# Two-layer trunk of sparse attention, mLSTM, MLP and gated embedding blocks

A Trainium2 kernel in Tile, and a series of changes to it. Each change is traced through the code, then its result is given.

The methods of `Trunk` emit nothing on the chip; each call such as `nc.vector.tensor_tensor` records an `Op` in `Plan`, and `add` derives its predecessors in `op.after` from overlapping views, each buffer's first write and the `chain` and `hold` settings. `schedule` then simulates the five engines: an op is pushed once all its predecessors have ended and the lag after them has passed, each idle engine takes the ready op of highest rank that fits `ROOMS` and `CAPS`, and each new `Buf` whose room is in `ROOMS` pops a place from that room's list in `free`. A place returns to that list only by an event pushed when the buffer's last user has ended. `issue` replays `self.order`, giving every placed buffer the tag `f"{b.room}{b.place}"` with `bufs=1`. NoSync edges from `behind` keep each engine in the planned sequence and chain the first writers of each place, while the semaphores come from tracked accesses.

## The inputs

The reference program's inputs, by name, type and shape:

~~~text
x: float32 [1, 512, 1024]
p: float32 [2, 1, 512, 256]
positions: int32 [1, 512]
g_mix: float32 [2, 1024]
w_in: float32 [2, 1024, 2640]
g_cq: float32 [2, 256]
w_q_up: float32 [2, 256, 512]
w_iq_up: float32 [2, 256, 512]
g_qn: float32 [2, 64]
g_kn: float32 [2, 64]
g_ik: float32 [2, 64]
conv_w: float32 [2, 4, 1024]
conv_b: float32 [2, 1024]
i_bias: float32 [2, 4]
f_bias: float32 [2, 4]
g_mh: float32 [2, 4, 128]
w_out: float32 [2, 1024, 1024]
g_mlp: float32 [2, 1024]
w_ff1: float32 [2, 1024, 4096]
w_ff2: float32 [2, 4096, 1024]
g_ple: float32 [2, 1024]
w_ple_gate: float32 [2, 1024, 1024]
b_ple_gate: float32 [2, 1024]
w_ple: float32 [2, 256, 1024]
~~~

## The kernel

This version passes the check below. Parts that the changes do not touch are left out, as marked.

~~~python
import heapq
import numpy as np
import concourse.bass as bass
import concourse.tile as tile
from concourse import bacc, mybir
from concourse.bass_utils import run_bass_kernel_spmd
F32 = mybir.dt.float32
F32R = mybir.dt.float32r
I32 = mybir.dt.int32
AF = mybir.ActivationFunctionType
ALU = mybir.AluOpType
AX = mybir.AxisListType
L = 2
S = 512
D = 1024
KD = D // 128
NTB = S // 128
EPS = 1e-6
TOPK = 128
NEG = -3.0e38
TAKEN = -3.4e38
IDX_SCALE = (8 ** -0.5) * (64 ** -0.5)
NFF = 4
GA = 336
INV_FREQ = (1.0, 0.1939227432012558, 0.03760603070259094, 0.007292664609849453, 0.0014142135623842478,
            0.00027424818836152554, 5.3182957344688475e-05, 1.0313385246263351e-05)
C_MIX, C_MLP, C_PLE, C_BPLE, C_CQ, C_CB, C_CW, C_MH, NCF = 0, 8, 16, 24, 32, 34, 42, 74, 78
T_K, T_Q, T_I, T_F, NCT = 0, 192, 256, 260, 264
W_CQ, W_UP, W_QK, W_V, W_O, W_OUT, W_FF1, W_FF2, W_PLE, W_GATE, NW = 0, 2, 4, 12, 16, 20, 28, 60, 92, 94, 102
MARGIN = {"s": 10}
URGENT = {"cq": 60, "keys": 60, "index": 60, "queries": 20, "gates": 20, "values": 10, "conv": 10, "pw": -50,
          "attention": 20, "mlstm": 5}
class View:
    def __init__(self, buf, steps, index, p):
        self.buf, self.steps, self.index, self.p = buf, steps, index, p
    @property
    def shape(self):
        return (self.p[1] - self.p[0],) + self.index.shape
    def _with(self, step, index, p=None):
        return View(self.buf, self.steps + (step,), index, p or self.p)
    def __getitem__(self, key):
        key = key if isinstance(key, tuple) else (key,)
        lo, hi, _ = key[0].indices(self.p[1] - self.p[0])
        return self._with(("get", key), self.index[key[1:]], (self.p[0] + lo, self.p[0] + hi))
    def bitcast(self, dtype):
        return self._with(("bitcast", dtype), self.index)
    def unsqueeze(self, axis):
        return self._with(("unsqueeze", axis), np.expand_dims(self.index, axis - 1))
    def broadcast_to(self, shape):
        return self._with(("broadcast_to", shape), np.broadcast_to(self.index, shape[1:]))
    def split(self, inner):
        return self._with(("rearrange", "p (a b) -> p a b", inner), self.index.reshape(-1, inner))
    def flat(self):
        return self._with(("rearrange", "p a b -> p (a b)", None), self.index.reshape(-1))
    def real(self):
        ap = self.buf.tile
        for step in self.steps:
            if step[0] == "get":
                ap = ap[step[1]]
            elif step[0] == "rearrange":
                ap = ap.rearrange(step[1]) if step[2] is None else ap.rearrange(step[1], b=step[2])
            else:
                ap = getattr(ap, step[0])(step[1])
        return ap
class Buf:
    def __init__(self, kind, shape, dtype, name):
        self.kind, self.shape, self.dtype, self.name = kind, shape, dtype, name
        self.room = kind.split(".")[0]
        self.tile = self.place = None
        self.wrote, self.read = [], []
        self.users = 0
        index = np.arange(int(np.prod(shape[1:]))).reshape(shape[1:])
        self.view = View(self, (), index, (0, shape[0]))
class Op:
    __slots__ = ("n", "forms", "writes", "reads", "after", "before", "rank", "ready", "left", "new", "start", "form",
                 "end", "label", "stage", "begin")
class Engine:
    def __init__(self, plan, name):
        self.plan, self.name = plan, name
    def __getattr__(self, method):
        return lambda *a, **k: self.plan.add([(self.name, method, a, k)])
class Plan:
    ENGINES = ("vector", "scalar", "gpsimd", "tensor", "sync")
    HOP = 200.0
    def __init__(self, rooms, caps):
        self.ops, self.rooms, self.caps = [], rooms, caps
        for e in self.ENGINES:
            setattr(self, e, Engine(self, e))
        self.chain, self.tail, self.hold = None, {}, None
        self.bufs = 0
        self.label, self.stage = None, 0
    def buf(self, kind, shape, dtype):
        self.bufs += 1
        return Buf(kind, list(shape), dtype, f"{kind.replace('.', '_')}_{self.bufs}").view
    def add(self, forms):
        op = Op()
        op.n, op.forms, op.after, op.before, op.new = len(self.ops), forms, {}, [], []
        op.label, op.stage = self.label, self.stage
        engine, method, args, kw = forms[0]
        writes = [kw["out"]] if "out" in kw else [args[0]]
        if kw.get("accum_out") is not None:
            writes.append(kw["accum_out"])
        reads = [v for v in list(args if "out" in kw else args[1:]) + [v for k, v in kw.items()
                                                                      if k not in ("out", "accum_out")]]
        op.writes = [v for v in writes if isinstance(v, View)]
        op.reads = [v for v in reads if isinstance(v, View)]
        for v, w in [(v, False) for v in op.reads] + [(v, True) for v in op.writes]:
            b = v.buf
            whole = b.room == "ps"
            lo, hi = (0, 1 << 30) if whole else (int(v.index.min()), int(v.index.max()))
            if not b.wrote:
                assert w, (b.name, method)
                op.new.append(b)
                b.first = op
            elif b.first is not op:
                op.after[b.first.n] = True
            def hit(x):
                return lo <= x[2] and x[1] <= hi and (whole or (v.p[0] < x[3][1] and x[3][0] < v.p[1]))
            def covered(x):
                return x[0] is not op and lo <= x[1] and x[2] <= hi and v.p[0] <= x[3][0] and x[3][1] <= v.p[1]
            for x in b.wrote + (b.read if w else []):
                if x[0] is not op and hit(x):
                    op.after[x[0].n] = True
            me = (op, lo, hi, v.p)
            if w:
                b.wrote = [x for x in b.wrote if not covered(x)] + [me]
                b.read = [x for x in b.read if not covered(x)]
            else:
                b.read.append(me)
        for b in {id(v.buf): v.buf for v in op.reads + op.writes}.values():
            b.users += 1
        if self.chain and engine == "tensor":
            if self.chain in self.tail:
                op.after[self.tail[self.chain]] = True
            self.tail[self.chain] = op.n
        if self.hold is not None:
            op.after[self.hold.n] = True
        self.ops.append(op)
        return op
    @staticmethod
    def cost(form):
        engine, method, args, kw = form
        out = kw["out"] if "out" in kw else args[0]
        views = [v for v in list(args) + list(kw.values()) if isinstance(v, View)]
        if engine == "sync":
            v = out if isinstance(out, View) else views[0]
            return 60.0 + v.index.size * v.shape[0] * 4 / 357.0
        n = max(v.index.size for v in views if v is not kw.get("accum_out"))
        columns = [v for v in views if v.index.size == 1 and n > 1]
        inputs = [v for v in views if v is not out and v.index.size > 1]
        bank = any(v.buf.room == "ps" for v in views)
        if engine == "tensor":
            single = (args[1] if len(args) > 1 else kw["lhsT"]).buf.dtype == F32R
            n = out.index.size
            if method == "transpose":
                return 56.0 if single else 109.0
            return max(107.0, n / 2.4 + 3) if single else max(214.0, n / 0.6 + 3)
        if engine == "scalar":
            return (51 if bank else 93) + n * 0.834 + 93 * len([v for v in columns if v is not out]) \
                + (0 if "accum_out" in kw and kw["accum_out"] is not None else 0)
        if engine == "gpsimd":
            return 100 + n * {"tensor_tensor": 2.25, "memset": 0.5, "affine_select": 1.0}.get(method, 1.4)
        if method == "reciprocal":
            return 69 + 6.25 * n
        if method == "tensor_tensor_scan":
            return 69 + 2.08 * n
        if method in ("tensor_copy", "tensor_scalar") and not bank and "accum_out" not in kw:
            return 69 + n * 0.52 + (61 if columns else 0)
        return 69 + n * 1.042 + (61 if columns and method == "scalar_tensor_tensor" else 0)
    def lag(self, a, b):
        ea, eb = a.forms[0][0], b.forms[0][0]
        if ea == "sync":
            return 2000.0
        return 0.0 if ea == eb else self.HOP
    def schedule(self):
        ops = self.ops
        for op in ops:
            for a in op.after:
                ops[a].before.append(op.n)
        for op in reversed(ops):
            c = min(self.cost(f) for f in op.forms)
            op.rank = c + max((ops[b].rank + self.lag(op, ops[b]) for b in op.before), default=0.0)
            op.left, op.ready, op.start = len(op.after), 0.0, None
        for op in ops:
            op.rank += 1000.0 * URGENT.get(op.label, 0) - 1e7 * op.stage
        free = {k: list(range(n)) for k, n in self.rooms.items()}
        held = dict.fromkeys(self.caps, 0)
        queues = {e: {} for e in self.ENGINES}
        busy = dict.fromkeys(self.ENGINES, False)
        events, now, done = [], 0.0, 0
        live = {}
        def push(op):
            key = tuple(sorted(b.kind for b in op.new))
            for e in {f[0] for f in op.forms}:
                heapq.heappush(queues[e].setdefault(key, []), (-op.rank, op.n))
        def fits(op, relaxed=False):
            need = {}
            for b in op.new:
                need[b.room] = need.get(b.room, 0) + 1
            for k, n in need.items():
                if k not in free:
                    continue
                if len(free[k]) < n + (0 if relaxed else MARGIN.get(op.new[0].kind, 0)):
                    return False
            for b in op.new:
                for group, (kinds, cap) in self.caps.items():
                    if b.kind in kinds and held[group] >= cap:
                        return False
            return True
        for op in ops:
            if not op.left:
                push(op)
        order = []
        while done < len(ops):
            moved, relaxed = True, False
            while moved or not (events or relaxed):
                relaxed = not moved
                moved = False
                for e in self.ENGINES:
                    if busy[e]:
                        continue
                    best = None
                    for key, q in queues[e].items():
                        while q and ops[q[0][1]].start is not None:
                            heapq.heappop(q)
                        if q and (best is None or q[0] < best[0]):
                            op = ops[q[0][1]]
                            if fits(op, relaxed):
                                best = (q[0], q)
                    if best is None:
                        continue
                    op = ops[heapq.heappop(best[1])[1]]
                    op.form = next(f for f in op.forms if f[0] == e)
                    op.start = op.begin = now
                    for b in op.new:
                        live[b.name] = (b, op.label, round(now / 1000))
                        if b.room in free:
                            b.place = free[b.room].pop(0)
                        for group, (kinds, cap) in self.caps.items():
                            if b.kind in kinds:
                                held[group] += 1
                    busy[e] = True
                    order.append(op)
                    op.end = now + self.cost(op.form)
                    heapq.heappush(events, (op.end, 0, op.n, e))
                    moved = True
                    if relaxed:
                        break
            if not events:
                stuck = [(o.n, o.label, [b.kind for b in o.new]) for e in self.ENGINES for q in queues[e].values()
                         for _, i in q[:3] for o in (ops[i],) if o.start is None]
                self.live = live
                self.stuck = []
                raise RuntimeError(f"no place: {done} of {len(ops)} {stuck[:20]} { {k: len(v) for k, v in free.items()} } {held}")
            now, what, n, e = heapq.heappop(events)
            op = ops[n]
            if what == 0:
                busy[e] = False
                done += 1
                for b in op.before:
                    o = ops[b]
                    o.ready = max(o.ready, now + (self.HOP if self.lag(op, o) and e != "sync" else self.lag(op, o)))
                    o.left -= 1
                    if not o.left:
                        if o.ready <= now:
                            push(o)
                        else:
                            heapq.heappush(events, (o.ready, 1, o.n, None))
                for b in {id(v.buf): v.buf for v in op.reads + op.writes}.values():
                    b.users -= 1
                    if not b.users:
                        heapq.heappush(events, (now + self.HOP, 2, n, b.name))
                        self.gone[b.name] = b
            elif what == 1:
                push(op)
            else:
                b = self.gone.pop(e)
                live.pop(b.name)
                if b.room in free:
                    free[b.room].append(b.place)
                for group, (kinds, cap) in self.caps.items():
                    if b.kind in kinds:
                        held[group] -= 1
        self.order, self.span = order, now
    gone = {}
    def issue(self, nc, tc, pools):
        def value(x):
            return x.real() if isinstance(x, View) else x
        def behind(ins, other):
            tc.add_manual_dep(ins, other.name, mybir.DependencyInfo(mybir.DependencyClass.NoSync,
                                                                    mybir.DependencyReason.DATA), reason="order")
        last, first = {}, {}
        for op in self.order:
            for b in op.new:
                tag = b.name if b.place is None else f"{b.room}{b.place}"
                b.tile = pools[b.room].tile(b.shape, b.dtype, name=b.name, tag=tag, bufs=1)
            e, method, args, kw = op.form
            ins = getattr(getattr(nc, e), method)(*[value(x) for x in args], **{k: value(x) for k, x in kw.items()}).ins
            op.start = ins
            if e in last:
                behind(ins, last[e])
            last[e] = ins
            for b in op.new:
                if b.place is not None:
                    if (b.room, b.place) in first:
                        behind(ins, first[b.room, b.place])
                    first[b.room, b.place] = ins
class Trunk:
    def __init__(self, plan, ap):
        self.nc, self.ap = plan, ap
        self.pw = {}
    def slot(self, shape, dtype=F32, tag="s"):
        return self.nc.buf(tag, shape, dtype)
    def tiny(self, shape, dtype=F32, tag="tiny"):
        if int(np.prod(shape[1:])) > 16:
            tag = "wide"
        return self.nc.buf(tag, shape, dtype)
    def keep(self, shape, dtype=F32):
        return self.nc.buf("const", shape, dtype)
    def psum(self, kind, shape=(128, 512), dtype=F32):
        return self.nc.buf("ps." + kind, shape, dtype)
    def setup(self):
        nc = self.nc
        self.ident = self.keep([128, 128], F32)
        nc.gpsimd.memset(self.ident, 0.0)
        nc.gpsimd.affine_select(out=self.ident, in_=self.ident, pattern=[[-1, 128]], compare_op=ALU.not_equal, fill=1.0,
                                base=0, channel_multiplier=1)
        self.identr = self.keep([128, 128], F32R)
        nc.vector.tensor_copy(self.identr, self.ident)
        self.ones = self.keep([128, 128], F32)
        nc.gpsimd.memset(self.ones, 1.0)
        self.triu = self.keep([128, 128], F32)
        nc.gpsimd.affine_select(out=self.triu, in_=self.ones, pattern=[[1, 128]], compare_op=ALU.is_ge,
                                fill=0.0, base=0, channel_multiplier=-1)
        self.cmask = self.keep([128, 128], F32)
        nc.gpsimd.memset(self.cmask, 0.0)
        nc.gpsimd.affine_select(out=self.cmask, in_=self.cmask, pattern=[[-1, 128]], compare_op=ALU.is_ge,
                                fill=-1e30, base=0, channel_multiplier=1)
        self.negsel = self.keep([4, 4, 128], F32)
        nc.gpsimd.memset(self.negsel, 0.0)
        nc.gpsimd.affine_select(out=self.negsel, in_=self.negsel, pattern=[[-1, 4], [0, 128]],
                                compare_op=ALU.not_equal, fill=-1.0, base=0, channel_multiplier=1)
        self.cf, self.ct = [], []
        for l in range(L):
            f = self.keep([128, NCF], F32)
            nc.sync.dma_start(f, self.ap["cf"][l])
            t = self.keep([128, NCT], F32)
            nc.sync.dma_start(t, self.ap["ct"][l])
            b = self.keep([128, KD], F32)
            nc.vector.tensor_scalar(b, f[:, C_BPLE:C_BPLE + KD], 0.5, None, op0=ALU.mult)
# ... lines 351 to 355 left out
    def rope_tables(self):
        nc, v = self.nc, self.nc.vector
        pos = self.keep([128, NTB], I32)
        nc.sync.dma_start(pos, self.ap["pos"])
        posf = self.keep([128, NTB], F32)
        v.tensor_copy(posf, pos)
        self.cc = self.keep([128, NTB, 16], F32)
        self.sn = self.keep([128, NTB, 16], F32)
        def t(dtype=F32):
            return self.tiny([128, NTB, 8], dtype)
        ang = t()
        for i, inv in enumerate(INV_FREQ):
# ... lines 368 to 373 left out
        for bits in (6, 15, 24, None):
            piece = float(np.float32(rest)) if bits is None else float(np.floor(rest * 2.0 ** bits) / 2.0 ** bits)
            rest -= piece
            r2 = t()
# ... lines 378 to 384 left out
        for i in range(1, 18):
            fact.append(fact[-1] * i)
        def horner(first):
            p = t()
            terms = [(-1.0) ** j / fact[2 * j + first] for j in range(1, 8)]
            v.tensor_scalar(p, u, terms[-1], None, op0=ALU.mult)
            for c in terms[-2::-1]:
                v.scalar_tensor_tensor(p, p, c, u, op0=ALU.add, op1=ALU.mult)
            return p
# ... lines 394 to 403 left out
    def weight(self, ap, cols=1024, pool=False):
        nc = self.nc
        raw = self.slot([128, cols], F32, "raw")
        nc.sync.dma_start(raw, ap)
        hi, lo = self.slot([128, cols], F32R, "hi"), self.slot([128, cols], F32R, "lo")
        nc.scalar.activation(hi, raw, AF.Copy)
        args = ((lo, raw, hi.bitcast(F32)), {"op": ALU.subtract})
        nc.add([(e, "tensor_tensor") + args for e in (("vector", "gpsimd") if pool else ("vector",))])
        return hi, lo
    def wtile(self, l, i, pool=False):
        return self.weight(self.ap["ws"][l, i], pool=pool)
    def rsqrt(self, v, shape):
        nc = self.nc
        y, t, t2 = self.tiny(shape), self.tiny(shape), self.tiny(shape)
        nc.vector.tensor_scalar(y.bitcast(I32), v.bitcast(I32), -0.5, float(0x5F3759DF), op0=ALU.mult, op1=ALU.add)
        for _ in range(3):
            nc.vector.scalar_tensor_tensor(t, y, -0.5, y, op0=ALU.mult, op1=ALU.mult)
            nc.vector.tensor_tensor(t2, t, v, op=ALU.mult)
            nc.vector.scalar_tensor_tensor(y, t2, 1.5, y, op0=ALU.add, op1=ALU.mult)
        return y
    def split_block(self, src, gain, hi, lo):
        nc = self.nc
        nc.scalar.activation(hi, src, AF.Copy, scale=gain)
        nc.vector.scalar_tensor_tensor(lo, src, gain, hi.bitcast(F32), op0=ALU.mult, op1=ALU.subtract)
    def prep(self, l, gcol):
# ... lines 429 to 431 left out
        for k in range(KD):
# ... lines 433 to 436 left out
            nc.scalar.activation(sq, self.h[k], AF.Square)
            if acc is None:
                acc = sq
            else:
                nacc = self.slot([128, S])
                nc.gpsimd.tensor_tensor(nacc, acc, sq, op=ALU.add)
                acc = nacc
        return xs, acc
    def token_r(self, acc, dim):
        nc = self.nc
        ps = self.psum("tr")
        for tb in range(NTB):
            nc.tensor.matmul(ps[:, tb:tb + 1], acc[:, tb * 128:(tb + 1) * 128], self.ones[:, 0:1],
                             start=True, stop=True)
        v = self.tiny([128, NTB])
        nc.vector.tensor_scalar(v, ps[:, 0:NTB], 1.0 / dim, EPS, op0=ALU.mult, op1=ALU.add)
        return self.rsqrt(v, [128, NTB])
    def spread(self, r):
        nc = self.nc
        d4 = self.slot([128, NTB, 128])
        nc.vector.tensor_tensor(d4, self.ident.unsqueeze(1).broadcast_to([128, NTB, 128]),
                                r.unsqueeze(2).broadcast_to([128, NTB, 128]), op=ALU.mult)
        ps = self.psum("tr")
        nc.tensor.matmul(ps, self.ones, d4.flat(), start=True, stop=True)
        rbc = self.slot([128, S])
        nc.scalar.activation(rbc, ps, AF.Copy)
        return rbc
    def mm3(self, out, w, x, first, last):
        nc = self.nc
        head = nc.tensor.matmul(out, w[0], x[0], start=first, stop=False)
        nc.tensor.matmul(out, w[0], x[1], start=False, stop=False)
        return head, nc.tensor.matmul(out, w[1], x[0], start=False, stop=last)
    def token_step(self, o, w, cols, x, k, per, tb, first, last):
        nc = self.nc
        c = slice((k % per) * cols, (k % per + 1) * cols)
        t = slice(tb * 128, (tb + 1) * 128)
        head = nc.tensor.matmul(o, x[0][:, t], w[0][:, c], start=first, stop=False)
        nc.tensor.matmul(o, x[0][:, t], w[1][:, c], start=False, stop=False)
        return head, nc.tensor.matmul(o, x[1][:, t], w[0][:, c], start=False, stop=last)
    def rope(self, x, heads, blocks=range(NTB)):
        nc = self.nc
        for tb in blocks:
            u, w = self.slot([128, heads, 16], tag="s.u"), self.slot([128, heads, 16], tag="s.w")
            def b(tab, lo, hi):
                return tab[:, tb, lo:hi].unsqueeze(1).broadcast_to([128, heads, hi - lo])
            y = x[tb]
            nc.vector.tensor_tensor(u, y[:, :, 0:16], b(self.cc, 0, 16), op=ALU.mult)
            nc.vector.tensor_tensor(w[:, :, 0:8], y[:, :, 8:16], b(self.sn, 0, 8), op=ALU.mult)
            nc.vector.tensor_tensor(w[:, :, 8:16], y[:, :, 0:8], b(self.sn, 8, 16), op=ALU.mult)
            nc.vector.tensor_tensor(y[:, :, 0:16], u, w, op=ALU.add)
# ... lines 487 to 504 left out
    def stack(self, y, tb, outs):
        nc = self.nc
        for h0 in range(0, 8, 4):
            yh = y[:, h0:h0 + 4]
            sp = self.slot([128, 4, 2, 64], F32R, "s.sp")
            nc.scalar.activation(sp[:, :, 0, :], yh, AF.Copy)
            nc.vector.tensor_tensor(sp[:, :, 1, :], yh, sp[:, :, 0, :].bitcast(F32), op=ALU.subtract)
            ps = self.psum("tr", (128, 4, 128), F32R)
            for h in range(4):
                nc.tensor.transpose(ps[:, h], sp[:, h].flat(), self.identr)
            for h in range(4):
                self.evac(1, outs[h0 + h][:, tb * 128:(tb + 1) * 128], ps[:, h].bitcast(F32))
    def evac(self, act, o, i):
        if act:
            self.nc.scalar.activation(o, i, AF.Copy)
        else:
            self.nc.vector.tensor_copy(o, i)
# ... lines 522 to 537 left out
    def blocks(self, ws, xs):
        pss = [self.psum("proj") for _ in ws]
        steps = [(i, k) for i in range(len(ws)) for k in range(KD - 1)] + [(i, KD - 1) for i in range(len(ws))]
        for i, k in steps:
            c = slice(k * 128, (k + 1) * 128)
            self.mm3(pss[i], (ws[i][0][:, c], ws[i][1][:, c]), xs[k], k == 0, k == KD - 1)
        return pss
    def mix(self, l):
# ... lines 546 to 594 left out
        def up(tb, w):
            ps = self.psum("up")
            for k in range(2):
                self.token_step(ps, w, 512, cs[k], k, 2, tb, k == 0, k == 1)
            q = self.slot([128, 8, 64])
            nc.scalar.activation(q.flat(), ps, AF.Copy, scale=rc[:, tb:tb + 1])
            return q
# ... lines 602 to 610 left out
        for qb in range(1, NTB):
            W = 128 * (qb + 1)
# ... lines 613 to 644 left out
        def g4():
            return self.tiny([128, NTB, 4])
        def bias4(col):
            return ct[:, col:col + 4].unsqueeze(1).broadcast_to([128, NTB, 4])
# ... lines 649 to 747 left out
        for qb in range(NTB):
            W = 128 * (qb + 1)
            nm, sm = self.tiny([128, 8]), self.tiny([128, 8])
            po = self.psum("po")
            for h in range(8):
# ... lines 753 to 773 left out
                for sb in range(qb + 1):
                    nc.tensor.matmul(po[:, h * 64:(h + 1) * 64], et[:, sb * 128:(sb + 1) * 128],
                                     at[:, sb, 192 + g * 64:256 + g * 64], start=sb == 0, stop=sb == qb)
            rs = self.tiny([128, 8])
            nc.vector.reciprocal(rs, sm)
            o = self.slot([128, 8, 64])
# ... lines 780 to 783 left out
        for f in range(4):
            pt = self.psum("tr", (128, NTB, 128))
            for tb in range(NTB):
                nc.tensor.transpose(pt[:, tb], att[tb][:, 2 * f:2 * f + 2].flat(), self.ident)
            hi, lo = self.slot([128, S], F32R), self.slot([128, S], F32R)
            nc.scalar.activation(hi, pt.flat(), AF.Copy)
            nc.vector.tensor_tensor(lo, pt.flat(), hi.bitcast(F32), op=ALU.subtract)
            cat_att.append((hi, lo))
        nc.label = "mlstm"
        cat = []
        for h in range(4):
            pn = self.psum("tr")
            nc.tensor.matmul(pn, self.negsel[:, h], mrow, start=True, stop=True)
            nmx = self.slot([128, S], tag="s.nmx")
            nc.scalar.activation(nmx, pn, AF.Copy)
            ptile = []
            for sb in range(NTB):
                N = S - 128 * sb
                t = slice(sb * 128, S)
                d = self.slot([128, S], tag="s.d")
                nc.scalar.activation(d[:, 0:N], nmx[:, t], AF.Exp, bias=a[:, sb, h:h + 1])
                nc.gpsimd.affine_select(out=d[:, 0:128], in_=d[:, 0:128], pattern=[[1, 128]], compare_op=ALU.is_ge,
                                        fill=0.0, base=0, channel_multiplier=-1)
                ps = self.psum("sc")
                nc.chain = "ml"
                nc.tensor.matmul(ps[:, 0:N], mqk[4 + h][:, sb * 128:(sb + 1) * 128], mqk[h][:, t], start=True, stop=True)
                nc.vector.scalar_tensor_tensor(d[:, 0:N], ps[:, 0:N], 0.25 * 128 ** -0.5, d[:, 0:N],
                                               op0=ALU.mult, op1=ALU.mult)
                ptile.append(d)
            pnum = [self.psum("pn"), self.psum("pn")]
            def where(tb):
                return pnum[tb // 3][:, (tb % 3) * 129:(tb % 3) * 129 + 129]
            w, ss, da = self.tiny([128, NTB]), self.tiny([128, NTB]), self.tiny([128, NTB])
            nc.chain = "mlv"
            for tb in range(NTB):
                for sb in range(tb + 1):
                    c = (tb - sb) * 128
                    nc.tensor.matmul(where(tb), ptile[sb][:, c:c + 128], vx[:, sb, h], start=sb == 0, stop=sb == tb)
            nc.chain = None
            for tb in range(NTB):
# ... lines 824 to 826 left out
            nc.scalar.activation(da[:, 3:4], where(3)[:, 128:129], AF.Abs)
            nc.vector.tensor_tensor(w, da, emt[:, :, h], op=ALU.max)
            rw, vv, v2 = self.tiny([128, NTB]), self.tiny([128, NTB]), self.tiny([128, NTB])
            nc.vector.reciprocal(rw, w)
            nc.vector.tensor_tensor(vv, rw, rw, op=ALU.mult)
            nc.vector.scalar_tensor_tensor(v2, ss, 1.0 / 128, vv, op0=ALU.mult, op1=ALU.mult)
            nc.vector.tensor_scalar(v2, v2, EPS, None, op0=ALU.add)
            rr = self.rsqrt(v2, [128, NTB])
            cm = self.tiny([128, NTB])
            nc.vector.tensor_tensor(cm, rr, rw, op=ALU.mult)
            hn = self.slot([128, NTB, 128], tag="s.hn")
# ... lines 838 to 844 left out
            for tb in range(NTB):
                nc.tensor.transpose(pt[:, tb], hg[:, tb], self.ident)
            hi, lo = self.slot([128, S], F32R), self.slot([128, S], F32R)
            self.split_block(pt.flat(), hmh[:, h:h + 1], hi, lo)
            cat.append((hi, lo))
        nc.label = "out"
        nc.chain = "out"
        cat += cat_att
# ... lines 853 to 860 left out
    def mlp(self, l):
        nc = self.nc
        nc.stage = 3 * l + 1
        nc.label = "mlp"
        xs, acc = self.prep(l, C_MLP)
        nc.chain = "mlp"
        fs, state = {}, {}
        def act(i, ps):
            if "r" not in state:
                state["r"] = self.spread(self.token_r(acc, D))
            v = self.slot([128, S], tag="s.v")
            nc.vector.scalar_tensor_tensor(v, ps, 0.0, state["r"], op0=ALU.max, op1=ALU.mult)
            hi, lo = self.slot([128, S], F32R), self.slot([128, S], F32R)
            nc.scalar.activation(hi, v, AF.Square)
            sq = self.slot([128, S], tag="s.vv")
            nc.add([(e, "tensor_tensor", (sq, v, v), {"op": ALU.mult}) for e in ("vector", "gpsimd")])
            nc.vector.tensor_tensor(lo, sq, hi.bitcast(F32), op=ALU.subtract)
            fs[i] = (hi, lo)
        def ff1(i, n=1):
            for j, ps in enumerate(self.blocks([self.wtile(l, W_FF1 + i + j) for j in range(n)], xs)):
                act(i + j, ps)
        def ff2(c):
            for n in range(KD):
                ps, = self.blocks([self.wtile(l, W_FF2 + KD * c + n)], [fs[KD * c + k] for k in range(KD)])
                nc.vector.tensor_tensor(self.h[n], self.h[n], ps, op=ALU.add)
        ff1(0, 3)
        for i in range(3, KD + 1):
            ff1(i)
        for c in range(NFF):
            ff2(c)
            for i in range(KD * (c + 1) + 1, min(KD * (c + 2) + 1, KD * NFF)):
                ff1(i)
        nc.chain = None
    def ple(self, l):
        nc = self.nc
        nc.stage = 3 * l + 2
        nc.label = "ple"
        hb = self.cf[l][1]
        xs, acc = self.prep(l, C_PLE)
        nc.chain = "mlp"
        rbc = None
        for n0, cnt in ((0, 3), (3, 1), (4, 1), (5, 1), (6, 1), (7, 1)):
            for j, ps in enumerate(self.blocks([self.wtile(l, W_GATE + n0 + j) for j in range(cnt)], xs)):
                n = n0 + j
                if rbc is None:
                    rbc = self.spread(self.token_r(acc, D))
                t = self.slot([128, S])
                nc.vector.tensor_tensor(t, ps, rbc, op=ALU.mult)
                th = self.slot([128, S])
                nc.scalar.activation(th, t, AF.Tanh, scale=0.5, bias=hb[:, n:n + 1])
                z = self.slot([128, S])
                nc.vector.scalar_tensor_tensor(z, th, 1.0, self.pw[l][n], op0=ALU.add, op1=ALU.mult)
                nc.vector.tensor_tensor(self.h[n], self.h[n], z, op=ALU.add)
                if l == L - 1:
                    nc.sync.dma_start(self.ap["out"][n], self.h[n])
        nc.chain = None
    def run(self):
        nc = self.nc
        self.h = []
        for k in range(KD):
            t = self.keep([128, S])
            nc.sync.dma_start(t, self.ap["xt"][k])
            self.h.append(t)
        self.setup()
        for l in range(L):
            self.mix(l)
            self.mlp(l)
            self.ple(l)
ROOMS = {"s": 60, "raw": 3, "hi": 4, "lo": 4, "at": 1, "vx": 1, "tiny": 48, "wide": 16, "m8": 4, "ps": 8}
CAPS = {"long": (("ps.proj", "ps.po", "ps.pn"), 6), "short": (("ps.sc", "ps.tr", "ps.up"), 4)}
CAPS.update((k, ((k,), n)) for k, n in {
    "ps.proj": 4, "ps.po": 1, "ps.pn": 2, "ps.sc": 3, "ps.tr": 2, "ps.up": 2, "s.e": 4, "s.et": 3, "s.t": 2, "s.th": 2,
    "s.d": 8, "s.nmx": 2, "s.junk": 2, "s.hn": 2, "s.sq": 3, "s.u": 2, "s.w": 2, "s.kh": 2, "s.kl": 2, "s.sp": 3,
    "s.v": 3, "s.vv": 3, "s.idx": 3}.items())
def build(nc, ap):
    plan = Plan(ROOMS, CAPS)
    Trunk(plan, ap).run()
    plan.schedule()
    with tile.TileContext(nc) as tc:
        with tc.tile_pool(name="sb", bufs=1) as sb, \
                tc.tile_pool(name="ps", bufs=1, space=bass.MemoryType.PSUM) as ps:
            plan.issue(nc, tc, {k: ps if k == "ps" else sb for k in list(ROOMS) + ["const"]})
    return plan
def col_blocks(w):
    l, k, n = w.shape
    return w.reshape(l, k // 128, 128, n // 128, 128).transpose(0, 3, 2, 1, 4).reshape(l, n // 128, 128, k)
def row_pairs(w):
    l, k, n = w.shape
    return w.reshape(l, k // 256, 2, 128, n).transpose(0, 1, 3, 2, 4).reshape(l, k // 256, 128, 2 * n)
def columns(v):
    l = v.shape[0]
    return v.reshape(l, -1, 128).transpose(0, 2, 1)
def layout(A):
# ... lines 954 to 974 left out
    }
    return {k: np.ascontiguousarray(v) for k, v in arrays.items()}
def kernel(x, p, positions, g_mix, w_in, g_cq, w_q_up, w_iq_up, g_qn, g_kn, g_ik, conv_w, conv_b, i_bias, f_bias,
           g_mh, w_out, g_mlp, w_ff1, w_ff2, g_ple, w_ple_gate, b_ple_gate, w_ple):
    arrays = layout({k: np.asarray(v) for k, v in locals().items()})
    nc = bacc.Bacc("TRN2", target_bir_lowering=False, num_devices=1)
    ap = {k: nc.dram_tensor(k, list(v.shape), mybir.dt.from_np(v.dtype), kind="ExternalInput").ap()
          for k, v in arrays.items()}
    ap["out"] = nc.dram_tensor("out", [KD, 128, S], F32, kind="ExternalOutput").ap()
    build(nc, ap)
    nc.finalize()
    res = run_bass_kernel_spmd(nc, [arrays], core_ids=[0]).results[0]["out"]
    return np.ascontiguousarray(np.asarray(res).reshape(D, S).T).reshape(1, S, D)
~~~

## The check

Each version is built for the chip and then run in the instruction-level simulator with its race detector on. The run must end, and the outputs must be finite and agree with the reference within bounds. A version can fail by a data race (a PSUM bank conflict among them), a semaphore race, a deadlock, NaN or inf, wrong values, a read of memory that it has not written, or a refusal by the build. The simulator fills memory that was never written with NaN and refuses most reads of bytes that still belong to an earlier tile. Tile gives a tile its slot at its first write; tiles of one tag take their slots in the order in which the code first writes them, while other ready work may be reordered; a deadlock over slots is found when the kernel is built.

## Change 1, to the kernel above

This one passes the check and is taken as given; a later change starts from it.

~~~diff
--- before.py
+++ after.py
@@ -167,11 +167,15 @@
         if method in ("tensor_copy", "tensor_scalar") and not bank and "accum_out" not in kw:
             return 69 + n * 0.52 + (61 if columns else 0)
         return 69 + n * 1.042 + (61 if columns and method == "scalar_tensor_tensor" else 0)
-    def lag(self, a, b):
-        ea, eb = a.forms[0][0], b.forms[0][0]
-        if ea == "sync":
-            return 2000.0
-        return 0.0 if ea == eb else self.HOP
+    @staticmethod
+    def lag(a, b):
+        if a == b:
+            return {"vector": 110.0, "scalar": 60.0, "gpsimd": 100.0}.get(a, 0.0)
+        if b == "sync":
+            return 1220.0
+        if a == "sync":
+            return 900.0
+        return 320.0 if b == "tensor" else 200.0 if a == "tensor" else 150.0
     def schedule(self):
         ops = self.ops
         for op in ops:
@@ -179,7 +183,8 @@
                 ops[a].before.append(op.n)
         for op in reversed(ops):
             c = min(self.cost(f) for f in op.forms)
-            op.rank = c + max((ops[b].rank + self.lag(op, ops[b]) for b in op.before), default=0.0)
+            op.rank = c + max((ops[b].rank + self.lag(op.forms[0][0], ops[b].forms[0][0]) for b in op.before),
+                              default=0.0)
             op.left, op.ready, op.start = len(op.after), 0.0, None
         for op in ops:
             op.rank += 1000.0 * URGENT.get(op.label, 0) - 1e7 * op.stage
@@ -259,7 +264,7 @@
                 done += 1
                 for b in op.before:
                     o = ops[b]
-                    o.ready = max(o.ready, now + (self.HOP if self.lag(op, o) and e != "sync" else self.lag(op, o)))
+                    o.ready = max(o.ready, now + self.lag(e, o.forms[0][0]))
                     o.left -= 1
                     if not o.left:
                         if o.ready <= now:
~~~

## Change 2, on top of change 1

~~~diff
--- before.py
+++ after.py
@@ -318,7 +318,7 @@
         return self.nc.buf(tag, shape, dtype)
     def tiny(self, shape, dtype=F32, tag="tiny"):
         if int(np.prod(shape[1:])) > 16:
-            tag = "wide"
+            tag = "tiny2"
         return self.nc.buf(tag, shape, dtype)
     def keep(self, shape, dtype=F32):
         return self.nc.buf("const", shape, dtype)
@@ -931,7 +931,7 @@
             self.mix(l)
             self.mlp(l)
             self.ple(l)
-ROOMS = {"s": 60, "raw": 3, "hi": 4, "lo": 4, "at": 1, "vx": 1, "tiny": 48, "wide": 16, "m8": 4, "ps": 8}
+ROOMS = {"s": 60, "raw": 3, "hi": 4, "lo": 4, "at": 1, "vx": 1, "tiny": 48, "tiny2": 16, "m8": 4, "ps": 8}
 CAPS = {"long": (("ps.proj", "ps.po", "ps.pn"), 6), "short": (("ps.sc", "ps.tr", "ps.up"), 4)}
 CAPS.update((k, ((k,), n)) for k, n in {
     "ps.proj": 4, "ps.po": 1, "ps.pn": 2, "ps.sc": 3, "ps.tr": 2, "ps.up": 2, "s.e": 4, "s.et": 3, "s.t": 2, "s.th": 2,
~~~

The change renames the room for `tiny` buffers of more than 16 elements per partition from `wide` to `tiny2`, in `tiny` and in `ROOMS`. Two things are to be checked: whether every buffer of the renamed kind finds its room in `free` and `pools`, and whether each tag built as `f"{b.room}{b.place}"` stands for one place of one room only.

`self.room = kind.split(".")[0]` turns kind `tiny2` into room `tiny2`. `free` is built from `ROOMS`, which now has `"tiny2": 16`, and `build` makes the pools from `list(ROOMS)`. Each such buffer gets a place from 0 to 15 and the pool `sb`, so the lookup holds.

The tag has no separator between room and place. `tiny` has 48 places and makes `tiny0` to `tiny47`; `tiny2` makes `tiny20` to `tiny29` and `tiny210` to `tiny215`. Ten tags, `tiny21` among them, name two places each, with one slot. `fits` counts the two lists apart, and `lag` leaves 110 ns between dependent vector steps, in which vector takes other ready work.

So a vector step, such as the `tensor_tensor` on `t2` in `rsqrt`, comes to first write a `tiny` buffer at one of these places, say 21, while `tiny2` place 1 is live: one slot, none free. The slot waits for the `tiny2` buffer's later reads; vector makes such reads in `horner`, and in `rsqrt` on a shape of more than 16 elements per partition. `behind(ins, last[e])` sets them behind the waiting write. Write waits for slot, slot for read, read for write. `raw` places stay held too where `weight`'s subtraction sits behind on vector.

Verdict: it deadlocks.

Result: the version deadlocked.

~~~text
DeadlockException: Deadlock detected!
Tile tiny_1629_6585 (needed by I-6586, InstTensorTensor from kernel.py::303) is waiting for a slot of tag 'tiny21' of pool 'sb' (bufs=1); all of that tag's slots are held by tiny2_1392_6268.
Tile raw_1715_6845 (needed by I-6846, InstDMACopy from kernel.py::303) is waiting for a slot of tag 'raw2' of pool 'sb' (bufs=1); all of that tag's slots are held by raw_1651_6492.
If the tiles on a line above must be live at the same time, raise bufs= for their tag or give some of them another tag.
  line 989, in kernel: build(nc, ap)
  line 944, in build: with tile.TileContext(nc) as tc:
~~~

## Change 3, to the kernel above

~~~diff
--- before.py
+++ after.py
@@ -73,7 +73,7 @@
         self.view = View(self, (), index, (0, shape[0]))
 class Op:
     __slots__ = ("n", "forms", "writes", "reads", "after", "before", "rank", "ready", "left", "new", "start", "form",
-                 "end", "label", "stage", "begin")
+                 "end", "label", "stage")
 class Engine:
     def __init__(self, plan, name):
         self.plan, self.name = plan, name
@@ -231,7 +231,7 @@
                         continue
                     op = ops[heapq.heappop(best[1])[1]]
                     op.form = next(f for f in op.forms if f[0] == e)
-                    op.start = op.begin = now
+                    op.start = now
                     for b in op.new:
                         live[b.name] = (b, op.label, round(now / 1000))
                         if b.room in free:
@@ -286,25 +286,14 @@
     def issue(self, nc, tc, pools):
         def value(x):
             return x.real() if isinstance(x, View) else x
-        def behind(ins, other):
-            tc.add_manual_dep(ins, other.name, mybir.DependencyInfo(mybir.DependencyClass.NoSync,
-                                                                    mybir.DependencyReason.DATA), reason="order")
-        last, first = {}, {}
-        for op in self.order:
-            for b in op.new:
-                tag = b.name if b.place is None else f"{b.room}{b.place}"
-                b.tile = pools[b.room].tile(b.shape, b.dtype, name=b.name, tag=tag, bufs=1)
-            e, method, args, kw = op.form
-            ins = getattr(getattr(nc, e), method)(*[value(x) for x in args], **{k: value(x) for k, x in kw.items()}).ins
-            op.start = ins
-            if e in last:
-                behind(ins, last[e])
-            last[e] = ins
-            for b in op.new:
-                if b.place is not None:
-                    if (b.room, b.place) in first:
-                        behind(ins, first[b.room, b.place])
-                    first[b.room, b.place] = ins
+        with tc.manual_schedule():
+            for op in self.order:
+                for b in op.new:
+                    tag = b.name if b.place is None else f"{b.room}{b.place}"
+                    b.tile = pools[b.room].tile(b.shape, b.dtype, name=b.name, tag=tag, bufs=1)
+                e, method, args, kw = op.form
+                ins = getattr(getattr(nc, e), method)(*[value(x) for x in args], **{k: value(x) for k, x in kw.items()})
+                op.start = ins
 class Trunk:
     def __init__(self, plan, ap):
         self.nc, self.ap = plan, ap
~~~

The change drops the `begin` slot and replaces the manual NoSync edges in `issue` with one `tc.manual_schedule()` block around the issuing loop. Two things are to be checked: whether each engine's instructions still run in the sequence of `self.order` without `behind`, and whether every tile's first write comes, in that sequence, after the last use of the tile that held its tag before.

`op.begin` was stored in one line of `schedule` and no line of `Plan` reads it, so `self.order` is the sequence the kernel above had. `issue` walks that list and emits each `op.form` once, inside `tc.manual_schedule()`. The code therefore writes each engine's instructions as its subsequence of `self.order`, which the block, by its name, is to keep; tiles of one tag are first written in the code's order, as Tile does, and tracked accesses still order the data. Storing the call's result without `.ins` in `op.start` matters to nothing later.

A place returns by `free[b.room].append(b.place)` only in a release event, timed for `now + self.HOP` once `b.users` is 0. The next buffer pops it afterwards, so its first writer is appended to `order` behind every user of the old one. Tags are one per place: `tiny0` to `tiny47`, `wide0` to `wide15`, `m80` to `m83`, and a `const` buffer uses its own name.

An op is pushed only when `op.left` is 0, so data edges also run forward in `self.order`. The first instruction of `self.order` not yet issued then has every predecessor and every slot release before it, and no circle can form.

Verdict: it passes the check.

Result: the version passed the check.

## Change 4, on top of change 3

~~~diff
--- before.py
+++ after.py
@@ -302,7 +302,7 @@
         return self.nc.buf(tag, shape, dtype)
     def tiny(self, shape, dtype=F32, tag="tiny"):
         if int(np.prod(shape[1:])) > 16:
-            tag = "wide"
+            tag = "tiny2"
         return self.nc.buf(tag, shape, dtype)
     def keep(self, shape, dtype=F32):
         return self.nc.buf("const", shape, dtype)
@@ -915,7 +915,7 @@
             self.mix(l)
             self.mlp(l)
             self.ple(l)
-ROOMS = {"s": 60, "raw": 3, "hi": 4, "lo": 4, "at": 1, "vx": 1, "tiny": 48, "wide": 16, "m8": 4, "ps": 8}
+ROOMS = {"s": 60, "raw": 3, "hi": 4, "lo": 4, "at": 1, "vx": 1, "tiny": 48, "tiny2": 16, "m8": 4, "ps": 8}
 CAPS = {"long": (("ps.proj", "ps.po", "ps.pn"), 6), "short": (("ps.sc", "ps.tr", "ps.up"), 4)}
 CAPS.update((k, ((k,), n)) for k, n in {
     "ps.proj": 4, "ps.po": 1, "ps.pn": 2, "ps.sc": 3, "ps.tr": 2, "ps.up": 2, "s.e": 4, "s.et": 3, "s.t": 2, "s.th": 2,
~~~

The change renames the room for `tiny` buffers of more than 16 elements per partition from `wide` to `tiny2`, in a kernel that issues under `tc.manual_schedule()`. Two things are to be checked: whether the tags formed from `b.room` and `b.place` are distinct for all places of all rooms, and whether every `tiny2` buffer gets its place and pool through `ROOMS`.

`issue` builds each tag as `f"{b.room}{b.place}"`, room and number joined with nothing between. Room `tiny` has 48 places, giving `tiny0` to `tiny47`. Room `tiny2` has 16, giving `tiny20` to `tiny29` and then `tiny210` to `tiny215`. Ten strings coincide: `tiny` place 21 and `tiny2` place 1 are both `tiny21`, in pool `sb`, with `bufs=1`.

`ROOMS` has the key `tiny2`, so `free` and the pools both know it and each buffer gets a place. But the two lists are separate: `schedule` is free to pop place 21 of `tiny` while place 1 of `tiny2` is still in use, for it sees two places where there is one slot.

In `self.order` the vector step that first writes such a `tiny` buffer, for instance the `tensor_tensor` on `t2` in `rsqrt`, then precedes remaining reads of the `tiny2` buffer. Vector makes such reads in `horner`, and in `rsqrt` on a shape of more than 16 elements per partition; `tc.manual_schedule()`, put in place of `behind`, is taken to hold vector to the written sequence. The write needs the slot, of which none is free; the slot needs the read; the read stands behind the write. The circle closes on vector, and engines waiting for its results stop as well.

Verdict: it deadlocks.

Result: the version deadlocked.

~~~text
DeadlockException: Deadlock detected!
Tile tiny_1629_6584 (needed by I-6585, InstTensorTensor from kernel.py::295) is waiting for a slot of tag 'tiny21' of pool 'sb' (bufs=1); all of that tag's slots are held by tiny2_1392_6317.
Tile ps_sc_1511_6707 (needed by I-6708, InstMatmult from kernel.py::295) is waiting for a slot of tag 'ps2' of pool 'ps' (bufs=1); all of that tag's slots are held by ps_proj_1690_6486.
Tile raw_1657_6908 (needed by I-6909, InstDMACopy from kernel.py::295) is waiting for a slot of tag 'raw2' of pool 'sb' (bufs=1); all of that tag's slots are held by raw_1701_6520.
If the tiles on a line above must be live at the same time, raise bufs= for their tag or give some of them another tag.
  line 973, in kernel: build(nc, ap)
  line 928, in build: with tile.TileContext(nc) as tc:
~~~

## Change 5, to the kernel above

~~~diff
--- before.py
+++ after.py
@@ -73,7 +73,7 @@
         self.view = View(self, (), index, (0, shape[0]))
 class Op:
     __slots__ = ("n", "forms", "writes", "reads", "after", "before", "rank", "ready", "left", "new", "start", "form",
-                 "end", "label", "stage", "begin")
+                 "end", "label", "stage")
 class Engine:
     def __init__(self, plan, name):
         self.plan, self.name = plan, name
@@ -231,7 +231,7 @@
                         continue
                     op = ops[heapq.heappop(best[1])[1]]
                     op.form = next(f for f in op.forms if f[0] == e)
-                    op.start = op.begin = now
+                    op.start = now
                     for b in op.new:
                         live[b.name] = (b, op.label, round(now / 1000))
                         if b.room in free:
@@ -313,7 +313,7 @@
         return self.nc.buf(tag, shape, dtype)
     def tiny(self, shape, dtype=F32, tag="tiny"):
         if int(np.prod(shape[1:])) > 16:
-            tag = "wide"
+            tag = "tiny2"
         return self.nc.buf(tag, shape, dtype)
     def keep(self, shape, dtype=F32):
         return self.nc.buf("const", shape, dtype)
@@ -926,7 +926,7 @@
             self.mix(l)
             self.mlp(l)
             self.ple(l)
-ROOMS = {"s": 60, "raw": 3, "hi": 4, "lo": 4, "at": 1, "vx": 1, "tiny": 48, "wide": 16, "m8": 4, "ps": 8}
+ROOMS = {"s": 60, "raw": 3, "hi": 4, "lo": 4, "at": 1, "vx": 1, "tiny": 48, "tiny2": 16, "m8": 4, "ps": 8}
 CAPS = {"long": (("ps.proj", "ps.po", "ps.pn"), 6), "short": (("ps.sc", "ps.tr", "ps.up"), 4)}
 CAPS.update((k, ((k,), n)) for k, n in {
     "ps.proj": 4, "ps.po": 1, "ps.pn": 2, "ps.sc": 3, "ps.tr": 2, "ps.up": 2, "s.e": 4, "s.et": 3, "s.t": 2, "s.th": 2,
~~~

The change removes the `begin` field from `Op` and its assignment in `schedule`, and renames the `wide` room to `tiny2` in `tiny` and `ROOMS`. Two things are to be checked: whether no remaining code sets or reads `begin` on an `Op`, and whether `f"{b.room}{b.place}"` gives every place in `ROOMS` a tag that no other place has.

`begin` appears in `__slots__` and in `op.start = op.begin = now`, and the diff removes both. `build` calls `Trunk(plan, ap).run()` before `plan.schedule()`, so no `Trunk` line could have read a value set there, and `issue` uses `op.form`, `op.new` and `op.start` only. The field's removal holds.

The tag joins `b.room` and `b.place` directly. The 48 places of `tiny` yield `tiny0` to `tiny47`; the 16 of `tiny2` yield `tiny20` to `tiny29` and `tiny210` to `tiny215`. Ten tags serve two places each on one slot. `first[b.room, b.place]` still keeps `("tiny", 21)` and `("tiny2", 1)` apart, so no edge there orders the two holders of `tiny21`.

`schedule` is therefore free to start a buffer at `tiny` place 21 while `tiny2` place 1 has reads to come. Its first write, a vector step such as the `tensor_tensor` on `t2` in `rsqrt`, finds the slot taken: one slot, zero free. The slot returns after those reads; vector makes such reads in `horner`, and in `rsqrt` on a shape of more than 16 elements per partition, and `behind(ins, last[e])` chains them behind the waiting write. Write, slot, read and write form a closed circle.

Verdict: it deadlocks.

Result: the version deadlocked.

~~~text
DeadlockException: Deadlock detected!
Tile tiny_1629_6582 (needed by I-6583, InstTensorTensor from kernel.py::298) is waiting for a slot of tag 'tiny21' of pool 'sb' (bufs=1); all of that tag's slots are held by tiny2_1392_6315.
Tile ps_sc_1511_6705 (needed by I-6706, InstMatmult from kernel.py::298) is waiting for a slot of tag 'ps2' of pool 'ps' (bufs=1); all of that tag's slots are held by ps_proj_1690_6484.
Tile raw_1657_6906 (needed by I-6907, InstDMACopy from kernel.py::298) is waiting for a slot of tag 'raw2' of pool 'sb' (bufs=1); all of that tag's slots are held by raw_1701_6518.
If the tiles on a line above must be live at the same time, raise bufs= for their tag or give some of them another tag.
  line 984, in kernel: build(nc, ap)
  line 939, in build: with tile.TileContext(nc) as tc:
~~~
